# A change to a kernel

A Trainium2 kernel in raw Bass. Each change is traced through the code before it is run; then its result is given, and at the end why.

## The inputs

From the reference program:

~~~python
D_MODEL = 1024
BATCH = 1
SEQ = 256
DEPTH = 1
D_MIX = D_MODEL
ATTN_WIDTH = D_MIX // 2
CONV_WIDTH = D_MIX - ATTN_WIDTH
N_HEADS = 8
HEAD_DIM = ATTN_WIDTH // N_HEADS
CONV_KERNEL = 31
MOBA_BLOCK = 256
MOBA_TOPK = 3
Q_CHUNK = 64
ROPE_THETA = 10000.0
D_FF = -(-8 * D_MODEL // (3 * 256)) * 256
EPS = 1e-6
D_IN = 3 * ATTN_WIDTH + 2 * CONV_WIDTH
DEPTH_2 = 2
CHUNK = 64
Q_BLOCK = 128
N_MIXERS = 2
N_HEADS_2 = 16
HEAD_DIM_2 = 64
D_ATT = N_HEADS_2 * HEAD_DIM_2
SSM_GROUP = 16
D_SSM = D_MODEL
N_GROUPS = D_SSM // SSM_GROUP
STATE = 64
_FF_RAW = -(-8 * D_MODEL // 3)
D_FF_2 = -(-_FF_RAW // 256) * 256
N_FOX = (DEPTH_2 + 1) // 2
N_S5 = DEPTH_2 // 2
DT_MIN = 1e-3
DT_MAX = 1e-1
_drawn_inputs = setup_inputs
def setup_inputs(seed=0):
    out = dict(first_inputs(seed))
    for name, value in second_inputs(seed + 1).items():
        if name != "x":
            out[name + "_2"] = value
    return out
def setup_inputs(seed=0):
    import zlib
    import numpy as np
    out = dict(_drawn_inputs(seed))
    spreads = {}
    factors = {'norm1_g': 3.243,
     'glu_b': 3.31,
     'q_norm_g': 8.0,
     'k_norm_g': 8.0,
     'conv_ln_g': 3.288,
     'conv_ln_b': 3.356,
     'norm2_g': 2.704,
     'fox_q_gain_2': 4.9,
     'fox_k_gain_2': 4.862,
     's5_lam_re_2': 200.0,
     'mix_post_gain_2': 12.055,
     'ffn_pre_gain_2': 7.476,
     'ffn_post_gain_2': 42.208,
     's5_log_dt_2': 54.784,
     's5_lam_im_2': 50.032,
     's5_b_re_2': 64.0,
     's5_b_im_2': 64.0,
     's5_c_re_2': 64.0,
     's5_c_im_2': 64.0}
    for name, (base, spread) in spreads.items():
        noise = np.random.default_rng([zlib.crc32(name.encode()), seed]).standard_normal(out[name].shape)
        drawn = base * np.exp(spread * noise) if base else spread * noise
        out[name] = jnp.asarray(drawn.astype(out[name].dtype))
    for name, factor in factors.items():
        out[name] = (out[name] * factor).astype(out[name].dtype)
    return out
~~~

## The kernel

This version passes the check below. Parts that the changes do not touch are left out, as marked.

~~~python
import math
from contextlib import ExitStack
import numpy as np
import concourse.bass as bass
from concourse import mybir
F32 = mybir.dt.float32
F32R = mybir.dt.float32r
BF16 = mybir.dt.bfloat16
ACT = mybir.ActivationFunctionType
ALU = mybir.AluOpType
AX = mybir.AxisListType
P = 128
TOK = 256
RT = TOK // P
D = 1024
KT = D // P
# ... lines 17 to 29 left out
SC = 16
T = 8
NCH = TOK // T
GB = 4
NBLK = NG // GB
UNIT = 2048
RAW = 4
RING = 2
NEG = -3.0e38
NORMS = ("n1", "q", "k", "ln", "f1", "fp", "blk0", "blk1", "blk2", "blk3", "pm0", "f2", "pf0", "s", "pm1", "f3", "pf1")
NORM_COUNTS = {st: 1 if st in ("q", "k", "ln") or st[:3] == "blk" else RT for st in NORMS}
class Program:
# ... lines 42 to 46 left out
    KINDS = {
        "nat_ready": (("n1", "ao", "f1", "fp", "fo", "f2", "s", "f3"), 2),
        "transposed": (("n1", "ao", "f1", "fp", "fo", "f2", "s", "f3"), 8),
        "high_ready": (("n1", "ao", "f1", "fp", "fo", "f2", "s", "yg", "f3"), 8),
        "act_ready": (("n1", "ao", "f1", "fp", "fo", "f2", "s", "yg", "f3"), 8),
        "squares": (("n1", "f1", "fp", "pm0", "f2", "pf0", "s", "pm1", "f3", "pf1"), 2),
        "head_sums": (("q", "k", "ln", "blk0", "blk1", "blk2", "blk3"), 1),
        "var": (NORMS, NORM_COUNTS), "rstd": (NORMS, NORM_COUNTS),
        "first": (("o1", "f1", "o2", "f2", "o3", "f3"), 1),
        "x_ready": (("f1", "fp", "pm0", "pf0", "pm1", "pf1"), 2),
        "normed": (("pm0", "pf0", "pm1", "pf1"), 2),
        "sq": (("q", "k", "blk0", "blk1", "blk2", "blk3"), 2),
        "silu": (("f1", "f2", "f3"), FP), "prod": (("f1", "f2", "f3"), FP),
        "ghigh": (("f1", "f2", "f3"), FP), "glow": (("f1", "f2", "f3"), FP),
# ... lines 61 to 74 left out
    def sem(self, name):
        shared, _ = self.resolve(name)
        if shared not in self.sems:
            self.sems[shared] = self.ctx.enter_context(self.nc.semaphore(shared))
        return self.sems[shared]
    def past(self, name, value):
        return self.sem(name), self.resolve(name)[1] + value
    def plan_units(self):
# ... lines 83 to 113 left out
        ffn("f1", io["w_gate"][0], io["w_up"][0], io["w_down"][0])
# ... lines 115 to 119 left out
        ffn("f2", io["ffn_w_gate_2"][0], io["ffn_w_up_2"][0], io["ffn_w_down_2"][0])
# ... lines 121 to 123 left out
        ffn("f3", io["ffn_w_gate_2"][1], io["ffn_w_up_2"][1], io["ffn_w_down_2"][1])
    def place(self):
# ... lines 126 to 179 left out
        self.BB1, self.BB2 = pen("BB1", [P, NG, SC]), pen("BB2", [P, NG, SC])
        self.C12 = pen("C12", [P, 2, NG, SC])
        self.C1, self.C2 = self.C12[:, 0], self.C12[:, 1]
        self.F1, self.F2 = pen("F1", [P, NG, T + 1]), pen("F2", [P, NG, T + 1])
        self.G1, self.G2 = pen("G1", [P, NG, T]), pen("G2", [P, NG, T])
        pen = Pen(W0)
        self.rtb = pen("rtb", [P, 2, GB, T, SC])
        self.ob = pen("ob", [P, 2, GB, T + 1, SC])
        self.otmp = pen("otmp", [P, GB, T + 1, SC])
        self.rsb = pen("rsb", [P, 2, GB, P])
        self.ksb = pen("ksb", [P, 2, 2 * P])
        pen = Pen(W0)
        self.Bri = pen("Bri", [P, 2, NG, SC])
        self.btmp = pen("btmp", [P, NG, SC])
        self.AR, self.AI = pen("AR", [P, NG, T + 1]), pen("AI", [P, NG, T + 1])
# ... lines 195 to 238 left out
        self.Uall = pen("Uall", [P, 16, 4, NCH])
# ... lines 240 to 243 left out
        self.uT = self.nat[:].rearrange("p h (t j c) -> p h t j c", t=T, j=4)
        self.TTab = at("TTab", [P, NG, P], F32, R0)
        self.sgT, self.yoT = (at(n, [P, KT, TOK], F32, R0 + 8192 * i) for i, n in enumerate(("sgT", "yoT")))
        self.yoH, self.yoL = (at(n, [P, KT, TOK], F32R, R0 + 8192 * i) for i, n in ((2, "yoH"), (3, "yoL")))
        self.ygT = at("ygT", [P, KT, TOK], F32, self.where["Uall"])
        self.V = at("Vst", [P, NG, NCH], F32, self.where["actH"])
        self.W = at("Wst", [P, NG, NCH], F32, self.where["actL"])
        self.Ur = at("Ur", [P, 16, T, SC], F32, self.where["actL"])
        self.Vc = at("Vc", [P, 16, P], F32, self.where["actL"])
        self.Ysb = at("Ysb", [P, T, 16, SC], F32, self.where["CT"])
        self.ctmp1 = at("ctmp1", [P, NG, 16], F32, self.where["Uall"])
        self.ctmp2 = at("ctmp2", [P, NG, 16], F32, self.where["Uall"] + 4096)
# ... lines 256 to 258 left out
        self.Kd = dr("K_dram", [P, NBLK, 2 * P])
# ... lines 260 to 262 left out
    def load_unit(self, sp, n0, view, it=0):
        n = n0 + 4 * it
        if n0 >= RAW:
            sp.wait_ge(self.lo_done, n - RAW + 1)
        k = view.shape[1]
        dst = self.wraw[:, n0 % RAW, :].rearrange("p (k c) -> p k c", k=k)
        sp.dma_start(dst, view).then_inc(self.landed[n0 % RAW], 16)
    def split_high(self, act, n0, it=0):
# ... lines 271 to 275 left out
    def split_low(self, dve, n0, it=0):
# ... lines 277 to 280 left out
    def mm_features(self, pe, n0, bank, it=0, ready=None, order=range(KT)):
# ... lines 282 to 313 left out
    def mm_k_pair(self, pe, n0, base, xh, xl, k0, kn, waits=(), step=1, first=None):
# ... lines 315 to 342 left out
    def pe_turn(self, pe, st, banks, n=KT, scaled=True):
        def one(kt, r):
            out = self.tp_spot(kt, banks)[:, r * P:(r + 1) * P]
            cols = slice(kt * P, (kt + 1) * P)
            if scaled:
                return pe.matmul(out, self.x[:, r, cols], self.rdiag[:, r, :], start=True, stop=True)
            return pe.transpose(out, self.nat[:, r, cols], self.ident[:])
        early = len(banks) if scaled else 0
        for r in range(RT):
            pe.wait_ge(*self.past(st + "_nat_ready", r + 1))
            for kt in range(early):
                last = one(kt, r)
                if r == RT - 1:
                    last.then_inc(self.sem(st + "_transposed"), 1)
        for kt in range(early, n):
            if kt >= len(banks):
                pe.wait_ge(*self.past(st + "_act_ready", kt - len(banks) + 1))
            for r in range(RT):
                last = one(kt, r)
            last.then_inc(self.sem(st + "_transposed"), 1)
    def act_turn(self, act, st, banks, n=KT, gain=None):
        for kt in range(n):
            act.wait_ge(*self.past(st + "_transposed", kt + 1))
            g = 1.0 if gain is None else self.vec[:, gain + kt:gain + kt + 1]
            act.activation(self.actH[:, kt, :], self.tp_spot(kt, banks), ACT.Copy, scale=g)\
               .then_inc(self.sem(st + "_high_ready"), 1)
    def dve_turn(self, dve, st, banks, n=KT, gain=None):
        for kt in range(n):
            dve.wait_ge(*self.past(st + "_high_ready", kt + 1))
            hi = self.actH[:, kt, :].bitcast(F32)
            if gain is None:
                i = dve.tensor_tensor(self.actL[:, kt, :], self.tp_spot(kt, banks), hi, ALU.subtract)
            else:
                i = dve.scalar_tensor_tensor(self.actL[:, kt, :], self.tp_spot(kt, banks),
                                             self.vec[:, gain + kt:gain + kt + 1], hi, ALU.mult, ALU.subtract)
            i.then_inc(self.sem(st + "_act_ready"), 1)
    def act_squares(self, act, st, src, r, *ready):
        act.wait_ge(*ready)
        act.activation(self.nat[:, r, :], src, ACT.Square, accum_out=self.ss[:, r:r + 1])\
# ... lines 382 to 404 left out
    def dve_postnorm(self, dve, st, base, gain, gain_ready, gain_value):
        dve.wait_ge(*self.past(gain_ready, gain_value))
        g = gain[:].rearrange("p (a b) -> p a b", a=2)
# ... lines 408 to 417 left out
    def pe_pair(self, pe, st, n0, a, f0, it=0, f_step=0, ready=None):
# ... lines 419 to 425 left out
    def act_pair(self, act, st, n0, a, f0, it=0, f_step=0):
# ... lines 427 to 434 left out
        dst = self.gH[:, bass.ds(2 * f, 2), :] if f_step else self.gH[:, 2 * f:2 * f + 2, :]
        act.activation(dst, self.prod[:].rearrange("p (a b) -> p a b", a=2), ACT.Copy)\
           .then_inc(self.sem(st + "_ghigh"), 1)
    def dve_pair(self, dve, st, n0, a, f0, it=0, f_step=0):
# ... lines 439 to 452 left out
    def over_pairs(self, eng, one, prep=None):
# ... lines 454 to 456 left out
        with eng.Fori(0, (FP - 1) // 2) as it:
# ... lines 458 to 494 left out
    def pool_prep(self, pool, b0, it=0, step=0):
        b = b0 + step * it
        half = b0 // 2 + it if step else b0 // 2
        done = self.sem("prep_pool")
# ... lines 499 to 502 left out
        g = bass.ds(GB * b, GB) if step else slice(GB * b, GB * b + GB)
        def times(out, f, w, n):
            return pool.tensor_tensor(out, f[:, g, :].unsqueeze(3).to_broadcast([P, GB, n, SC]),
                                      w[:, g, :].unsqueeze(2).to_broadcast([P, GB, n, SC]), ALU.mult)
        if b0 > 0:
            pool.wait_ge(done, 6 * b)
        r, o, t = self.rtb[:, s], self.ob[:, s], self.otmp
        times(r, self.G1, self.BB1, T).then_inc(done, 1)
        times(t[:, :, 0:T, :], self.G2, self.BB2, T).then_inc(done, 1)
        pool.wait_ge(done, 6 * b + 2)
        pool.tensor_tensor(r, r, t[:, :, 0:T, :], ALU.add).then_inc(done, 1)
        times(o, self.F1, self.C1, T + 1).then_inc(done, 1)
        pool.wait_ge(done, 6 * b + 3)
        times(t[:], self.F2, self.C2, T + 1).then_inc(done, 1)
        pool.wait_ge(done, 6 * b + 5)
        pool.tensor_tensor(o, o, t[:], ALU.add).then_inc(done, 1)
    def pe_prep(self, pe, a, b0, it=0, step=0):
# ... lines 520 to 525 left out
        for i in range(GB):
# ... lines 527 to 529 left out
        for i in range(GB):
            last = pe.matmul(self.ps[32 * i:32 * i + 32, a + 3, 0:P],
                             self.rtb[:, s, i, T - 2:T, :].rearrange("p t c -> p (t c)"),
                             self.ob[:, s, i, 0:T, :].rearrange("p t c -> p (t c)"), start=True, stop=True)
        last.then_inc(self.sem("prep_kmul"), 1)
    def act_prep(self, act, a, b0, it=0, step=0):
# ... lines 536 to 540 left out
        act.activation(self.rsb[:, s], self.ps[:, a + 2, :].rearrange("p (i c) -> p i c", i=GB), ACT.Copy)\
# ... lines 542 to 546 left out
        g = bass.ds(GB * b, GB) if step else slice(GB * b, GB * b + GB)
        stored = self.sem(f"prep_stored{s}")
        act.dma_start(self.Rd[:, g, :], self.rsb[:, s]).then_inc(stored, 16)
        act.dma_start(self.Kd[:, bass.ds(b, 1) if step else slice(b, b + 1), :], self.ksb[:, s:s + 1])\
           .then_inc(stored, 16)
        act.dma_start(self.Od[:, g, :].rearrange("p g (t c) -> p g t c", c=SC),
                      self.ob[:, s, :, 1:T + 1, :]).then_inc(stored, 16)
# ... lines 554 to 621 left out
    def pe_heads(self, pe, st, src, heads, ready, value, banks, first_fill):
        pe.wait_ge(*self.past(ready, value))
        w = src.shape[-1]
        for f in range((heads[1] - heads[0]) // 2):
# ... lines 626 to 628 left out
            for i in range(2):
                for r in range(RT):
                    c = (2 * i + r) * P
                    last = pe.transpose(self.ps[0:w, banks[n % 2], c:c + P], src[:, r, heads[0] + 2 * f + i, :],
                                        self.ident[:])
            last.then_inc(self.sem(st + "_heads_in"), 1)
    def act_heads(self, act, st, dst, heads, banks, first_fill):
        w = dst.shape[0]
        for f in range((heads[1] - heads[0]) // 2):
# ... lines 638 to 640 left out
            act.activation(dst[:, h:h + 2, :], self.ps[0:w, banks[n % 2], :].rearrange("p (h t) -> p h t", h=2),
                           ACT.Copy).then_inc(self.sem(st + "_heads_out"), 1)
class Chain:
    def __init__(self, eng, sem):
        self.eng, self.sem, self.n = eng, sem, 0
# ... lines 646 to 649 left out
    def wait(self, n=None):
        self.eng.wait_ge(self.sem, self.n if n is None else n)
# ... lines 652 to 750 left out
def pool_s5_inputs(m, c, pool):
    s = m.small
    pool.wait_ge(*m.past("b_in", 16))
    z = [s[n][:].unsqueeze(2).to_broadcast([P, NG, SC]) for n in ("zr", "zi")]
# ... lines 755 to 759 left out
def pool_s5_powers(m, c, pool):
    powers(c, pool, m.AR, m.AI, (m.small["ar"][:], m.small["ai"][:]), m.atmp, m.atmp2, T + 1)
    pool.memset(m.zero1[:], 0.0).then_inc(m.sem("powers"), 1)
def s5_power_tables(m):
    up, dn = slice(0, 64), slice(64, 128)
    rev = slice(T - 1, None, -1)
    parts = []
    for out, top, sign_t, bottom, sign_b, ks in (
            (m.F1, m.AR, 1.0, m.AI, -1.0, slice(0, T + 1)), (m.F2, m.AI, -1.0, m.AR, -1.0, slice(0, T + 1)),
# ... lines 769 to 771 left out
def pool_s5_phases(m, c, pool):
# ... lines 773 to 775 left out
    while n < T:
# ... lines 777 to 779 left out
        c.step(pool.tensor_tensor(t[3], mg, mg, ALU.mult))
        c.wait()
        c.step(pool.tensor_tensor(cr, t[0], t[1], ALU.subtract))
        c.step(pool.tensor_scalar(ci, t[2], 2.0, None, ALU.mult))
        c.step(pool.tensor_copy(mg, t[3]))
        c.wait()
        n *= 2
    powers(c, pool, m.CT, m.ST, (cr, ci), m.ctmp1, m.ctmp2, NCH)
    c(pool.tensor_scalar(m.ST[64:128, :, :], m.ST[64:128, :, :], -1.0, None, ALU.mult))
    c.step(pool.memset(m.D0[:, :, 0:1], 0.0))
    c.step(pool.tensor_copy(m.D0[:, :, 1:NCH], mg.unsqueeze(2).to_broadcast([P, NG, NCH - 1])))
# ... lines 791 to 796 stand in the diff
def build(nc, io, out):
    with ExitStack() as ctx:
        m = Program(nc, ctx, io)
        sem, ps, first = m.sem, m.ps, m.first
        nmax, rsum, rinv = m.nmax, m.rsum, m.rinv
        block = ctx.enter_context(nc.Block())
        X_IN = io["x"][0]
        @block.sync
        def _(sp):
            for r in range(RT):
                sp.dma_start(m.x[:, r, :], X_IN[r * P:(r + 1) * P, :]).then_inc(sem(f"x_in{r}"), 16)
            def ffn(st, wg, wu):
                n = first[st + ".up"]
                def pair(n0, c, it):
                    for i, w in enumerate((wg, wu)):
                        v = w[:, bass.ds(c, 256)] if it is not None else w[:, c:c + 256]
                        m.load_unit(sp, n0 + i, v.rearrange("(k p) c -> p k c", p=P), 0 if it is None else it)
                pair(n, 0, None)
                with sp.Fori(0, (FP - 1) // 2) as it:
                    for j in range(2):
                        pair(n + 2 + 2 * j, 256 * (1 + j) + 512 * it, it)
                return n + 2 * FP
            n = 0
            starts = {first["f1.up"]: ("f1", io["w_gate"][0], io["w_up"][0]),
                      first["f2.up"]: ("f2", io["ffn_w_gate_2"][0], io["ffn_w_up_2"][0]),
                      first["f3.up"]: ("f3", io["ffn_w_gate_2"][1], io["ffn_w_up_2"][1])}
            while n < len(m.units):
                if n in starts:
                    n = ffn(*starts[n])
# ... lines 826 to 835 stand in the diff
                sp.wait_ge(*m.past("pf1_x_ready", r + 1))
                sp.dma_start(out[0, r * P:(r + 1) * P, :], m.x[:, r, :]).then_inc(sem("stored"), 16)
            sp.wait_ge(*m.past("stored", 16 * RT))
        @block.gpsimd
        def _(pool):
            c = pool_constants(m, pool)
            m.pool_rstd(pool, "n1", D, "n1_squares")
            pool.wait_ge(*m.past("qk_in", 16 * 2))
            for i in (0, 2):
                c(pool.tensor_scalar(m.qkg[:, i, :], m.qkg[:, i, :], HD ** -0.5, None, ALU.mult))
            for i in range(2):
# ... lines 847 to 860 left out
            def conv(k0, k1):
                acc = m.cacc[:, 2, :]
                for k in range(k0, k1):
                    w = m.taps[:, 4 * k + 2:4 * k + 3].to_broadcast([P, TOK])
                    src, out = m.hpad[:, 2, k:k + TOK], acc if k == 0 else m.ctmp[:]
                    c(pool.tensor_tensor(out, src, w, ALU.mult))
# ... lines 867 to 881 left out
            m.pool_rstd(pool, "f1", D, "f1_squares")
# ... lines 883 to 893 left out
            m.pool_rstd(pool, "fp", D, "fp_squares")
# ... lines 895 to 905 left out
            m.pool_rstd(pool, "f2", D, "f2_squares")
# ... lines 907 to 911 left out
                g = slice(16 * j, 16 * j + 16)
                pool.tensor_tensor(m.V[:, g, :], m.V[:, g, :], m.CT[:, g, :], ALU.mult).then_inc(sem("vc"), 1)
            for j in range(4):
                pool.wait_ge(*m.past("zs_done", j + 1))
                g = slice(16 * j, 16 * j + 16)
                pool.tensor_tensor(m.W[:, g, :], m.W[:, g, :], m.CT[:, g, :], ALU.mult).then_inc(sem("zc"), 1)
            m.pool_rstd(pool, "pm1", D, "pm1_squares")
            m.pool_rstd(pool, "f3", D, "f3_squares")
            m.pool_rstd(pool, "pf1", D, "pf1_squares")
        @block.tensor
        def _(pe):
# ... lines 923 to 929 stand in the diff
                if name == "v":
                    pe.wait_ge(*m.past("glu", 4))
                for h in range(2):
                    m.mm_half_k(pe, first[name] + h, banks, h)
            m.pe_heads(pe, "a1", m.qn[:].rearrange("p r (h d) -> p r h d", d=HD), (0, H1), "q_ready", 2, (2, 3), 0)
            m.pe_heads(pe, "a1", m.kn[:].rearrange("p r (h d) -> p r h d", d=HD), (0, H1), "k_ready", 2, (2, 3),
                       H1 // 2)
            pe.wait_ge(*m.past("a1_heads_out", H1))
            pe.wait_ge(*m.past("v_out", 2))
            def conv_and_norm(i):
                h, part = divmod(i, 3)
# ... lines 941 to 959 left out
                                             start=(j == 0), stop=(j == 3))
                    last.then_inc(sem("ln_second"), 1)
            m.pe_attention(pe, "a1", (0, H1), m.qt, m.kt1, m.vn, m.p1, m.pt1, (4, 5), (6, 7),
                           lambda r, h: ps[:, r, h * HD:(h + 1) * HD], conv_and_norm)
            m.pe_turn(pe, "ao", (0, 1, 2), n=4, scaled=False)
            n = first["o1"]
            ao = (("ao_act_ready", 1),)
            m.mm_k_pair(pe, n, 4, m.actH, m.actL, 0, KT, ao)
            pe.wait_ge(*m.past("ln_diag", 2))
            pe.matmul(ps[:, 3, 0:TOK], m.ones[:], m.diag[:], start=True, stop=True).then_inc(sem("ln_spread"), 1)
            m.mm_k_pair(pe, n + 1, 4, m.actH, m.actL, 2, KT, (("ao_act_ready", 3),))
# ... lines 971 to 980 stand in the diff
                for k in range(KT):
                    xh, xl = m.actH[:, k, r * P:(r + 1) * P], m.actL[:, k, r * P:(r + 1) * P]
                    o = ps[:, 0, H2 * r:H2 * r + H2]
                    pe.matmul(o, xh, m.wfH[:, k, :], start=(k == 0), stop=False)
                    pe.matmul(o, xh, m.wfL[:, k, :], start=False, stop=False)
                    last = pe.matmul(o, xl, m.wfH[:, k, :], start=False, stop=(k == KT - 1))
            last.then_inc(sem("f_done"), 1)
            n = first["fox"]
            for i, banks in enumerate(((4, 5), (6, 7), (4, 5))):
                if i == 2:
                    pe.wait_ge(*m.past("fox_out", 2))
# ... lines 992 to 1018 left out
                if i % 3 == 2:
                    return
                i = i // 3 * 2 + i % 3
                if i == 0:
                    pe.wait_ge(*m.past("half_out", 2))
                if i == 8:
                    pe.wait_ge(*m.past("fox_out", 14))
                m.mm_quarter(pe, n + 12 + i // 4, (4, 5), i // 4 % 2, i % 4)
            m.pe_attention(pe, "a2", (8, 16), m.qt2, m.kt2, m.va, m.p2, m.pt2, (0, 1), (2, 3),
                           lambda r, h: ps[:, 6 + r, (h - 8) * HD:(h - 7) * HD], others_b)
            m.pe_turn(pe, "fo", (0, 1, 2, 3), scaled=False)
            for i in range(4):
# ... lines 1031 to 1040 stand in the diff
            pe.wait_ge(*m.past("ut_d", 2))
            for h in range(2):
                for t in range(T):
                    i = T * h + t
                    last = pe.transpose(ps[:, 4 + i // 4, (i % 4) * P:(i % 4 + 1) * P],
                                        m.uT[:, h, t, :, :].rearrange("p j c -> p (j c)"), idn[:])
                    if i % 4 == 3:
                        last.then_inc(sem("u_chunked"), 1)
            for q in range(16):
                if q % 8 == 0:
                    pe.wait_ge(*m.past("ur_a", q // 8 + 1))
                    pe.wait_ge(*m.past("ur_d", q // 8 + 1))
# ... lines 1053 to 1059 left out
            for q in range(16):
                for j in range(4):
                    last = pe.matmul(ps[32 * j:32 * j + 32, 4 + q // 4, (q % 4) * P:(q % 4 + 1) * P],
                                     m.Uall[:, q, j, :], m.RTab[:, 16 * j + q, :], start=True, stop=True)
# ... lines 1064 to 1066 left out
                if q % 4 == 0:
                    pe.wait_ge(*m.past("vc_a" if q % 8 == 0 else "vc_d", q // 8 + 1))
                last = pe.transpose(ps[:, q // 4, (q % 4) * P:(q % 4 + 1) * P], m.Vc[:, q, :], idn[:])
                if q % 4 == 3:
                    last.then_inc(sem("v_turned"), 1)
            def swap(j, src, bank, ready, value, done):
                pe.wait_ge(*m.past(ready, value))
                pe.matmul(ps[:, bank, :], m.swap[:],
                          src[:, 16 * j:16 * j + 16, :].rearrange("p g c -> p (g c)"), start=True, stop=True)\
                  .then_inc(sem(done), 1)
            pe.wait_ge(*m.past("vo_a", 2))
            for j in range(4):
# ... lines 1079 to 1091 stand in the diff
            for h in range(2):
                pe.wait_ge(*m.past("y_out_a", h + 1))
                pe.wait_ge(*m.past("y_out_d", h + 1))
                for t in range(T):
                    i = T * h + t
                    last = pe.transpose(ps[:, 4 + i // 4, (i % 4) * P:(i % 4 + 1) * P],
                                        m.Ysb[:, t, 8 * h:8 * h + 8, :].rearrange("p q c -> p (q c)"), idn[:])
                last.then_inc(sem("y_turned"), 1)
            for i in range(4):
                m.mm_features(pe, first["glu"] + i, i, ready="yg_act_ready" if i == 0 else None,
                              order=Y_ORDER)
            for i in range(4):
# ... lines 1104 to 1110 stand in the diff
            s5 = {k: v[:] for k, v in m.small.items()}
            for t, name in ((m.vectors, "vectors"), (m.lamdt, "lamdt")):
                act.dma_start(t[:], io[name]).then_inc(sem(name + "_in"), 16)
            for r in range(RT):
# ... lines 1115 to 1121 stand in the diff
            act.dma_start(m.rope[:], io["rope"]).then_inc(sem("qk_in"), 16)
            act.dma_start(m.Bri[:], io["s5_b"]).then_inc(sem("b_in"), 16)
            act.dma_start(m.C12[:], io["s5_c"]).then_inc(sem("c_in"), 16)
            act.wait_ge(*m.past("lamdt_in", 16))
            act.activation(s5["dt"], s5["ldt"], ACT.Exp).then_inc(sem("dt"), 1)
            m.split_high(act, 2)
            m.split_high(act, 3)
            m.split_high(act, 4)
            for j in range(4):
                act.wait_ge(m.used, first["u"] + 3 + j // 2)
                act.activation(m.csig[:, j, :], ps[:, 2 + j // 2, (j % 2) * TOK:(j % 2 + 1) * TOK], ACT.Sigmoid,
                               bias=m.vec[:, GLUB + 4 + j:GLUB + 5 + j]).then_inc(sem("sig"), 1)
# ... lines 1134 to 1178 left out
            m.act_turn(act, "ao", (0, 1, 2), n=4)
            act.wait_ge(*m.past("powers", 1))
            for out, src, sign in s5_power_tables(m)[:4]:
                act.activation(out, src, ACT.Copy, scale=sign).then_inc(sem("tables_a"), 1)
            m.split_high(act, 12)
            act.wait_ge(*m.past("ln_second", 1))
            act.wait_ge(*m.past("ln_normed", 1))
            def cv_high(j):
                act.wait_ge(*m.past("cv_silu", j + 1))
                act.activation(m.actH[:, 4 + j, :], m.csq[:, j, :], ACT.Copy).then_inc(sem("cv_high"), 1)
            for j in range(4):
                act.activation(m.csq[:, j, :], m.cacc[:, j, :], ACT.Silu, scale=m.vec[:, LNG + j:LNG + j + 1],
                               bias=m.vec[:, LNB + j:LNB + j + 1]).then_inc(sem("cv_silu"), 1)
                if j > 0:
                    cv_high(j - 1)
            cv_high(3)
            m.split_high(act, 13)
# ... lines 1196 to 1202 stand in the diff
                m.act_squares(act, "fp", m.x[:, r, :], r, *m.past("fp_x_ready", r + 1))
            for i in range(2):
                act.wait_ge(*m.past(f"prep_stored{i}", 48 * (NBLK // 2) + 1))
            act.dma_start(m.wf[:], io["fox_w_in_2"][0][:, 4 * D:4 * D + H2].rearrange("(k p) c -> p k c", p=P))\
               .then_inc(sem("wf_in"), 16)
# ... lines 1208 to 1214 stand in the diff
            act.wait_ge(*m.past("f_abs", 1))
            act.activation(m.fl[:, 2], m.fl[:, 1], ACT.Exp, scale=-1.0).then_inc(sem("f_exp"), 1)
            act.wait_ge(*m.past("f_exp", 1))
            act.activation(m.fl[:, 3], m.fl[:, 2], ACT.Ln, bias=1.0).then_inc(sem("f_ln"), 1)
            n = first["fox"]
            def block_out(i, banks):
                act.wait_ge(m.used, n + 2 * i + 2)
                half = i // 3 if i < 6 else i - 6
                for r in range(RT):
                    b = ps[:, banks[r], :]
                    if i < 6 and i % 3 < 2:
# ... lines 1226 to 1228 left out
                    else:
                        f, dst = (ACT.Copy, m.va) if i < 6 else (ACT.Sigmoid, m.ga)
                        act.activation(dst[:, r, 512 * half:512 * half + 512], b, f).then_inc(sem("fox_out"), 1)
# ... lines 1232 to 1251 left out
                for j in units_done(h):
                    if j % 2 == 1:
                        block_out(j // 2, (6, 7) if h < 8 else (4, 5))
                        block_squares(j // 2)
                    m.split_high(act, n + j + 2)
                if h == 7:
                    m.act_heads(act, "a2", m.kt2, (8, 16), (2, 3), 8)
                    m.act_heads(act, "a2", m.qt2, (8, 16), (2, 3), 12)
            m.act_turn(act, "fo", (0, 1, 2, 3))
            n = first["o2"]
            for i in range(3):
# ... lines 1263 to 1269 stand in the diff
            m.act_norms(act, "pf0", "s", 0, "f2_first", n)
            act.dma_start(m.RTab[:], m.Rd).then_inc(sem("r_in"), 16)
# ... lines 1272 to 1278 stand in the diff
                   .then_inc(sem("yo_high"), 1)
            m.split_high(act, n + 1)
            for i in range(4):
                if i % 2 == 0:
                    act.wait_ge(m.used, n + i + 1)
                    act.activation(m.uT[:, :, :, i, :], ps[:, i, :].rearrange("p (h c t) -> p h t c", h=2, t=T),
                                   ACT.Copy).then_inc(sem("ut_a"), 1)
                if i < 3:
                    m.split_high(act, n + 2 + i)
            for h in range(2):
                act.wait_ge(*m.past("u_chunked", 2 * h + 1))
# ... lines 1290 to 1292 left out
            for b in range(2):
                act.wait_ge(*m.past("u_turned", b + 1))
                act.activation(m.Uall[:, 4 * b:4 * b + 4, :, :],
                               ps[:, b, :].rearrange("p (q j c) -> p q j c", q=4, j=4), ACT.Copy)\
                   .then_inc(sem("u_out_a"), 1)
            for b in (0, 2):
                act.wait_ge(*m.past("v_done", b + 1))
                act.activation(m.Vc[:, 4 * b:4 * b + 4, :], ps[:, 4 + b, :].rearrange("p (q s) -> p q s", q=4),
                               ACT.Copy).then_inc(sem("vc_a"), 1)
            for b in (0, 2):
                act.wait_ge(*m.past("v_turned", b + 1))
# ... lines 1304 to 1309 stand in the diff
                act.activation(m.Ysb[:, :, 4 * b:4 * b + 4, :].rearrange("p t q c -> p q t c"),
                               ps[:, b, :].rearrange("p (q t c) -> p q t c", q=4, t=T), ACT.Copy)\
                   .then_inc(sem("y_out_a"), 1)
            for i, kt in enumerate(Y_ORDER + (None,)):
                if kt is not None:
                    act.wait_ge(*m.past("y_sum", i + 1))
                    act.activation(m.ygT[:, kt, :], m.ygT[:, kt, :], ACT.Gelu_apprx_tanh).then_inc(sem("gelu"), 1)
                if i > 0:
                    act.wait_ge(*m.past("gelu", i))
                    act.activation(m.actH[:, Y_ORDER[i - 1], :], m.ygT[:, Y_ORDER[i - 1], :], ACT.Copy)\
                       .then_inc(sem("yg_high_ready"), 1)
            n = first["glu"]
            for i in range(4):
                act.wait_ge(m.used, n + i + 1)
                act.activation(m.sgT[:, 2 * i:2 * i + 2, :], ps[:, i, :].rearrange("p (k t) -> p k t", k=2), ACT.Sigmoid)\
                   .then_inc(sem("glu_sig"), 1)
                m.split_high(act, n + 2 + i)
                if i > 0:
                    yo_high(i - 1)
            yo_high(3)
            n = first["o3"]
# ... lines 1331 to 1337 stand in the diff
        @block.vector
        def _(dve):
            c = Chain(dve, sem("dve_chain"))
            s5 = {k: v[:] for k, v in m.small.items()}
# ... lines 1342 to 1348 stand in the diff
                dve.wait_ge(*m.past("sig", j + 1))
                dve.scalar_tensor_tensor(m.hpad[:, j, TAPS - 1:], ps[:, j // 2, (j % 2) * TOK:(j % 2 + 1) * TOK],
                                         m.vec[:, GLUB + j:GLUB + j + 1], m.csig[:, j, :], ALU.add, ALU.mult)\
                   .then_inc(sem("glu"), 1)
            m.split_low(dve, 5)
            dve.wait_ge(*m.past("angle", 1))
            dve.scalar_tensor_tensor(s5["ab"], s5["thr"], -1.0, s5["thr"], ALU.mult, ALU.max)\
               .then_inc(sem("abs_angle"), 1)
            taps_left = [(k, j) for k in range(TAPS) for j in range(2)]
            steps = {}
            def conv(count):
                for _ in range(min(count, len(taps_left))):
                    k, j = taps_left.pop(0)
                    w = m.taps[:, 4 * k + j:4 * k + j + 1]
                    src = m.hpad[:, j, k:k + TOK]
                    if k == 0:
                        if j == 0:
                            dve.wait_ge(*m.past("glu", 4))
                        i = dve.tensor_scalar(m.cacc[:, j, :], src, w, m.vec[:, DWB + j:DWB + j + 1], ALU.mult, ALU.add)
                    else:
                        c.wait(steps[j])
                        i = dve.scalar_tensor_tensor(m.cacc[:, j, :], src, w, m.cacc[:, j, :], ALU.mult, ALU.add)
# ... lines 1371 to 1436 left out
            m.dve_turn(dve, "ao", (0, 1, 2), n=4)
# ... lines 1438 to 1442 left out
            for out, src, sign in s5_power_tables(m)[4:]:
                dve.tensor_scalar(out, src, sign, None, ALU.mult).then_inc(sem("tables_d"), 1)
# ... lines 1445 to 1447 left out
            m.split_low(dve, 12)
            for j in range(4):
                dve.wait_ge(*m.past("cv_high", j + 1))
                dve.tensor_tensor(m.actL[:, 4 + j, :], m.csq[:, j, :], m.actH[:, 4 + j, :].bitcast(F32),
                                  ALU.subtract).then_inc(sem("conv_low"), 1)
            m.split_low(dve, 13)
            m.split_low(dve, 14)
            def residual(st, base, first, used):
                for r in range(RT):
                    dve.wait_ge(*(m.past(first, 1) if r == 0 else (m.used, used)))
                    xr = m.x[:, r, :].rearrange("p (a b) -> p a b", a=2)
# ... lines 1459 to 1471 stand in the diff
            dve.wait_ge(*m.past("f_done", 1))
            dve.wait_ge(*m.past("fb_in", 16))
            c(dve.tensor_tensor(m.fl[:, 0], ps[:, 0, 0:2 * H2].rearrange("p (r h) -> p r h", r=2),
                                m.fb[:].unsqueeze(1).to_broadcast([P, RT, H2]), ALU.add))
            dve.scalar_tensor_tensor(m.fl[:, 1], m.fl[:, 0], -1.0, m.fl[:, 0], ALU.mult, ALU.max)\
               .then_inc(sem("f_abs"), 1)
            dve.wait_ge(*m.past("f_ln", 1))
            dve.scalar_tensor_tensor(m.fl[:, 1], m.fl[:, 0], 0.0, m.fl[:, 3], ALU.min, ALU.subtract)\
               .then_inc(sem("logf"), 1)
            def head_sums(blk):
                st = f"blk{blk}"
# ... lines 1483 to 1525 left out
            def half_out(half, banks, done):
# ... lines 1527 to 1529 left out
                for r in range(RT):
                    dve.tensor_tensor(m.nat[:, r, 64 * h0:64 * h0 + 512].rearrange("p (h d) -> p h d", d=HD),
                                      ps[:, banks[r], :].rearrange("p (h d) -> p h d", d=HD),
                                      rinv[:, r, h0:h0 + 8].unsqueeze(2).to_broadcast([P, 8, HD]), ALU.mult)\
                       .then_inc(sem(done), 1)
            second = False
            m.dve_attention(dve, "a2", (0, 8), m.pt2, nmax, (0, 1), (2, 3), others)
            half_out(0, (4, 5), "half_out")
            second = True
            m.dve_attention(dve, "a2", (8, 16), m.pt2, nmax, (0, 1), (2, 3), others)
            half_out(1, (6, 7), "half_out")
            dve.wait_ge(*m.past("fox_out", 16))
            for r in range(RT):
                dve.wait_ge(*m.past("half_out", 3 + r))
# ... lines 1544 to 1564 stand in the diff
                    dve.wait_ge(m.used, n + i + 1)
                    dve.tensor_copy(m.uT[:, :, :, i, :], ps[:, i, :].rearrange("p (h c t) -> p h t c", h=2, t=T))\
                       .then_inc(sem("ut_d"), 1)
                if i < 3:
                    m.split_low(dve, n + 2 + i)
            for h in range(2):
                dve.wait_ge(*m.past("u_chunked", 2 * h + 2))
                dve.tensor_copy(m.Ur[:, 8 * h:8 * h + 8, 4:8, :].rearrange("p q t c -> p t q c"),
                                ps[:, 5 + 2 * h, :].rearrange("p (t q c) -> p t q c", t=4, q=8))\
                   .then_inc(sem("ur_d"), 1)
            for b in range(2, 4):
                dve.wait_ge(*m.past("u_turned", b + 1))
                dve.tensor_copy(m.Uall[:, 4 * b:4 * b + 4, :, :],
# ... lines 1578 to 1606 left out
            for b in (1, 3):
                dve.wait_ge(*m.past("y_done", b + 1))
                dve.tensor_copy(m.Ysb[:, :, 4 * b:4 * b + 4, :].rearrange("p t q c -> p q t c"),
                                ps[:, b, :].rearrange("p (q t c) -> p q t c", q=4, t=T)).then_inc(sem("y_out_d"), 1)
# ... lines 1611 to 1615 left out
            for i, kt in enumerate(Y_ORDER):
# ... lines 1617 to 1619 left out
                dve.scalar_tensor_tensor(m.ygT[:, kt, :].rearrange("p (c t) -> p t c", t=T), m.uT[:, h, :, j, :],
# ... lines 1621 to 1630 left out
                   .then_inc(sem("yo_low"), 1)
            n = first["glu"]
            for i in range(4):
                dve.wait_ge(*m.past("glu_sig", i + 1))
                t = slice(2 * i, 2 * i + 2)
                dve.tensor_tensor(m.yoT[:, t, :], m.ygT[:, t, :], m.sgT[:, t, :], ALU.mult).then_inc(sem("gated"), 1)
                m.split_low(dve, n + 2 + i)
                if i > 0:
                    yo_low(i - 1)
            yo_low(3)
            n = first["o3"]
            for i in range(1, 4):
# ... lines 1643 to 1649 stand in the diff
BIG = ["x", "w_in", "w_out", "w_gate", "w_up", "w_down", "fox_w_in_2", "fox_b_f_2", "fox_w_out_2", "s5_w_in_2",
       "s5_w_glu_2", "s5_w_out_2", "mix_post_gain_2", "ffn_post_gain_2", "ffn_w_gate_2", "ffn_w_up_2",
       "ffn_w_down_2"]
def rope_table():
    pos = np.arange(TOK, dtype=np.float32)
    inv = np.float32(10000.0) ** (-np.arange(0, HD, 2, dtype=np.float32) / np.float32(HD))
    ang = pos[:, None] * inv[None, :]
    cos, sin = np.cos(ang), np.sin(ang)
    table = np.stack([np.concatenate([cos, cos], 1), np.concatenate([-sin, sin], 1)], 1).astype(np.float32)
    return table.reshape(RT, P, 2, HD).transpose(1, 0, 2, 3)
def lay_out(inputs):
    a = {name: np.asarray(inputs[name]) for name in inputs}
    pieces = lambda v: v.reshape(-1, P).T
# ... lines 1663 to 1669 left out
    arrays["lamdt"] = np.stack([twice(a["s5_lam_re_2"][0].T), twice(a["s5_lam_im_2"][0].T),
# ... lines 1671 to 1688 left out
~~~

## The check

Each version is built for the chip and then run in the instruction-level simulator with its race detector on. The run must end, and the outputs must be finite and agree with the reference within bounds. A version can fail by a data race, a semaphore race, a deadlock, NaN or inf, wrong values, a read of memory that it has not written, or a refusal by the build. The simulator fills memory that was never written with NaN and refuses most reads of bytes that still belong to an earlier tile.

## Change 1, to the kernel above

~~~diff
--- before.py
+++ after.py
@@ -791,6 +791,11 @@
     c.wait()
     pool.memset(m.zero1[:], 0.0).then_inc(m.sem("phases"), 1)
 N1, N2, MIXPRE, FFNPRE, GLUB, DWB, LNG, LNB, SKIP = 0, 8, 16, 32, 48, 56, 60, 64, 68
+def load_kernels(m, eng, quad, done):
+    src = m.Kd.rearrange("(i h c) (j q) w -> h q c j i w", i=GB, h=2, q=4)[1, quad]
+    for t in range(T):
+        dst = m.TTab[SC * t:SC * t + SC, 16 * quad:16 * quad + 16, :].rearrange("c (j i) w -> c j i w", j=4)
+        eng.dma_start(dst, src[:, :, :, P - SC * t:2 * P - SC * t]).then_inc(m.sem(done), 16)
 def units_done(h):
     done = lambda h: 6 + 3 * h // 4 if h <= 8 else 12 + (h - 8) // 2
     return range(done(h), done(h + 1))
@@ -826,10 +831,8 @@
                 else:
                     if n == first["o3"] + 1:
                         sp.wait_ge(*m.past("v_done", 4))
-                        for t in range(T):
-                            sp.dma_start(m.TTab[SC * t:SC * t + SC].rearrange("c (b i) w -> c b i w", i=GB),
-                                         m.Kd.rearrange("(i h c) b w -> h c b i w", i=GB, h=2)[
-                                             1, :, :, :, P - SC * t:2 * P - SC * t]).then_inc(sem("t_in"), 16)
+                        for q in range(2):
+                            load_kernels(m, sp, q, "t_in_sp")
                     m.load_unit(sp, n, m.units[n][0])
                     n += 1
             for r in range(RT):
@@ -923,7 +926,7 @@
             idn = m.ident
             pe.wait_ge(*m.past("consts", 1))
             m.keep_warm(pe, 7, 8)
-            m.pe_turn(pe, "n1", (4, 5, 6, 7))
+            m.pe_turn(pe, "n1", (4, 5, 6, 7, 2, 3))
             for i in range(4):
                 m.mm_features(pe, first["u"] + i, i, ready="n1_act_ready" if i == 0 else None)
             for name, banks in (("q", (4, 5)), ("k", (6, 7)), ("v", (0, 1))):
@@ -971,10 +974,10 @@
             m.mm_k_pair(pe, n + 2, 4, m.actH, m.actL, 4, KT, (("conv_low", 1),))
             m.mm_k_pair(pe, n + 3, 4, m.actH, m.actL, 6, KT, (("conv_low", 3),), first="o1_first")
             m.keep_warm(pe, 3, 8)
-            m.pe_turn(pe, "f1", (0, 1, 2, 3))
+            m.pe_turn(pe, "f1", (0, 1, 2, 3, 6, 7))
             m.pe_ffn(pe, "f1", 4, prep=True)
             m.keep_warm(pe, 4)
-            m.pe_turn(pe, "fp", (0, 1, 2, 3))
+            m.pe_turn(pe, "fp", (0, 1, 2, 3, 4, 5))
             pe.wait_ge(*m.past("fp_act_ready", KT))
             pe.wait_ge(*m.past("wf_split", 2))
             for r in range(RT):
@@ -1031,10 +1034,10 @@
                 m.mm_k_pair(pe, first["o2"] + i, 4, m.actH, m.actL, 2 * i, KT,
                             (("fo_act_ready", 2 * i + 1),), first="o2_first" if i == 3 else None)
             m.keep_warm(pe, 3)
-            m.pe_turn(pe, "f2", (0, 1, 2, 3))
+            m.pe_turn(pe, "f2", (0, 1, 2, 3, 6, 7))
             m.pe_ffn(pe, "f2", 4)
             m.keep_warm(pe, 7)
-            m.pe_turn(pe, "s", (4, 5, 6, 7))
+            m.pe_turn(pe, "s", (4, 5, 6, 7, 2, 3))
             for i in range(4):
                 m.mm_features(pe, first["s"] + i, i, ready="s_act_ready" if i == 0 else None)
             pe.wait_ge(*m.past("ut_a", 2))
@@ -1079,13 +1082,14 @@
                 swap(j, m.V, 4 + j, "vo_d", 2, "vs_done")
             for j in range(4):
                 swap(j, m.W, j, "scanned", j + 1, "zs_done")
-            pe.wait_ge(*m.past("t_in", 16 * T))
             pe.wait_ge(*m.past("o_in", 16))
             pe.wait_ge(*m.past("states", 4))
             for q in range(16):
+                if q % 4 == 0:
+                    pe.wait_ge(*m.past("t_in_sp" if q < 8 else "t_in_act", 16 * T * (q // 4 % 2 + 1)))
                 for j in range(4):
                     o = ps[32 * j:32 * j + 32, q // 4, (q % 4) * P:(q % 4 + 1) * P]
-                    pe.matmul(o, m.Uall[:, q, j, :], m.TTab[:, 16 * j + q, :], start=True, stop=False)
+                    pe.matmul(o, m.Uall[:, q, j, :], m.TTab[:, 16 * (q // 4) + 4 * j + q % 4, :], start=True, stop=False)
                     last = pe.matmul(o, m.X33[:, 16 * j + q, 0:NCH], m.OTab[:, 16 * j + q, :], start=False, stop=True)
                 if q % 4 == 3:
                     last.then_inc(sem("y_done"), 1)
@@ -1104,7 +1108,7 @@
                 m.mm_k_pair(pe, first["o3"] + i, 4, m.yoH, m.yoL, 2 * i, KT, (("yo_low", i + 1),), step=0,
                             first="o3_first" if i == 3 else None)
             m.keep_warm(pe, 3)
-            m.pe_turn(pe, "f3", (0, 1, 2, 3))
+            m.pe_turn(pe, "f3", (0, 1, 2, 3, 6, 7))
             m.pe_ffn(pe, "f3", 4)
         @block.scalar
         def _(act):
@@ -1115,7 +1119,7 @@
                 m.act_squares(act, "n1", m.x[:, r, :], r, *m.past(f"x_in{r}", 16))
             m.split_high(act, 0)
             act.wait_ge(*m.past("vectors_in", 16))
-            m.act_turn(act, "n1", (4, 5, 6, 7), gain=N1)
+            m.act_turn(act, "n1", (4, 5, 6, 7, 2, 3), gain=N1)
             m.split_high(act, 1)
             act.dma_start(m.qkg[:].rearrange("p a d -> p (a d)"), io["head_gains"].to_broadcast([P, 4 * HD]))\
                .then_inc(sem("qk_in"), 16)
@@ -1196,7 +1200,7 @@
             m.split_high(act, 14)
             for r in range(RT):
                 m.act_squares(act, "f1", m.x[:, r, :], r, *m.past("f1_x_ready", r + 1))
-            m.act_turn(act, "f1", (0, 1, 2, 3), gain=N2)
+            m.act_turn(act, "f1", (0, 1, 2, 3, 6, 7), gain=N2)
             m.split_high(act, 15)
             m.act_ffn(act, "f1", 4, prep=True)
             for r in range(RT):
@@ -1208,7 +1212,7 @@
             act.dma_start(m.fb[:], io["fox_b_f_2"].to_broadcast([P, H2])).then_inc(sem("fb_in"), 16)
             act.dma_start(m.gb[0][:], io["mix_post_gain_2"][0:1, :].to_broadcast([P, D])).then_inc(sem("gain0_in"), 16)
             act.dma_start(m.gb[1][:], io["ffn_post_gain_2"][0:1, :].to_broadcast([P, D])).then_inc(sem("gain1_in"), 16)
-            m.act_turn(act, "fp", (0, 1, 2, 3), gain=MIXPRE)
+            m.act_turn(act, "fp", (0, 1, 2, 3, 4, 5), gain=MIXPRE)
             act.wait_ge(*m.past("wf_in", 16))
             act.activation(m.wfH[:], m.wf[:], ACT.Copy).then_inc(sem("wf_high"), 1)
             m.split_high(act, first["fox"] + 1)
@@ -1263,7 +1267,7 @@
                 m.split_high(act, n + 2 + i)
             m.act_norms(act, "pm0", "f2", 4, "o2_first", n + 4)
             act.dma_start(m.gb[0][:], io["mix_post_gain_2"][1:2, :].to_broadcast([P, D])).then_inc(sem("gain0_in"), 16)
-            m.act_turn(act, "f2", (0, 1, 2, 3), gain=FFNPRE)
+            m.act_turn(act, "f2", (0, 1, 2, 3, 6, 7), gain=FFNPRE)
             m.split_high(act, n + 5)
             m.act_ffn(act, "f2", 4)
             n = first["s"]
@@ -1272,7 +1276,7 @@
             act.dma_start(m.OTab[:], m.Od).then_inc(sem("o_in"), 16)
             act.wait_ge(*m.past("pf0_normed", 2))
             act.dma_start(m.gb[1][:], io["ffn_post_gain_2"][1:2, :].to_broadcast([P, D])).then_inc(sem("gain1_in"), 16)
-            m.act_turn(act, "s", (4, 5, 6, 7), gain=MIXPRE + 8)
+            m.act_turn(act, "s", (4, 5, 6, 7, 2, 3), gain=MIXPRE + 8)
             def yo_high(i):
                 act.wait_ge(*m.past("gated", i + 1))
                 act.activation(m.yoH[:, 2 * i:2 * i + 2, :], m.yoT[:, 2 * i:2 * i + 2, :], ACT.Copy)\
@@ -1304,6 +1308,8 @@
                 act.activation(m.V[:].rearrange("p (j q) c -> p q j c", j=4)[:, 4 * b:4 * b + 4],
                                ps[:, b, :].rearrange("p (q j c) -> p q j c", q=4, j=4), ACT.Copy)\
                    .then_inc(sem("vo_a"), 1)
+            for q in range(2, 4):
+                load_kernels(m, act, q, "t_in_act")
             m.split_high(act, n + 5)
             for b in (0, 2):
                 act.wait_ge(*m.past("y_done", b + 1))
@@ -1331,7 +1337,7 @@
             for i in range(1, 4):
                 m.split_high(act, n + 1 + i)
             m.act_norms(act, "pm1", "f3", 4, "o3_first", n + 4)
-            m.act_turn(act, "f3", (0, 1, 2, 3), gain=FFNPRE + 8)
+            m.act_turn(act, "f3", (0, 1, 2, 3, 6, 7), gain=FFNPRE + 8)
             m.split_high(act, n + 5)
             m.act_ffn(act, "f3", 4)
             m.act_norms(act, "pf1", None, 0, "f3_first", len(m.units))
@@ -1342,7 +1348,7 @@
             m.dve_scale(dve, "n1")
             m.split_low(dve, 0)
             dve.wait_ge(*m.past("vectors_in", 16))
-            m.dve_turn(dve, "n1", (4, 5, 6, 7), gain=N1)
+            m.dve_turn(dve, "n1", (4, 5, 6, 7, 2, 3), gain=N1)
             for i in range(1, 5):
                 m.split_low(dve, i)
             for j in range(4):
@@ -1459,13 +1465,13 @@
                     dve.tensor_tensor(xr, xr, m.acc_row(base, r), ALU.add).then_inc(sem(st + "_x_ready"), 1)
             residual("f1", 4, "o1_first", m.first["o1"] + 4)
             m.dve_scale(dve, "f1")
-            m.dve_turn(dve, "f1", (0, 1, 2, 3), gain=N2)
+            m.dve_turn(dve, "f1", (0, 1, 2, 3, 6, 7), gain=N2)
             m.split_low(dve, 15)
             m.dve_ffn(dve, "f1", 4)
             n = first["fox"]
             residual("fp", 0, "f1_first", n)
             m.dve_scale(dve, "fp")
-            m.dve_turn(dve, "fp", (0, 1, 2, 3), gain=MIXPRE)
+            m.dve_turn(dve, "fp", (0, 1, 2, 3, 4, 5), gain=MIXPRE)
             dve.wait_ge(*m.past("wf_high", 1))
             dve.tensor_tensor(m.wfL[:], m.wf[:], m.wfH[:].bitcast(F32), ALU.subtract).then_inc(sem("wf_split"), 2)
             m.split_low(dve, n + 1)
@@ -1544,21 +1550,21 @@
                 dve.wait_ge(*m.past("fo_gated", r + 1))
                 t = m.nat[:, r, 512:D]
                 dve.tensor_tensor(t, t, m.ga[:, r, 512:D], ALU.mult).then_inc(sem("fo_nat_ready"), 1)
+            m.dve_turn(dve, "fo", (0, 1, 2, 3))
             for j in units_done(15):
                 m.split_low(dve, n + j + 2)
-            m.dve_turn(dve, "fo", (0, 1, 2, 3))
             n = first["o2"]
             for i in range(3):
                 m.split_low(dve, n + 2 + i)
             m.dve_postnorm(dve, "pm0", 4, m.gb[0], "gain0_in", 16)
             m.dve_scale(dve, "f2")
-            m.dve_turn(dve, "f2", (0, 1, 2, 3), gain=FFNPRE)
+            m.dve_turn(dve, "f2", (0, 1, 2, 3, 6, 7), gain=FFNPRE)
             m.split_low(dve, n + 5)
             m.dve_ffn(dve, "f2", 4)
             m.dve_postnorm(dve, "pf0", 0, m.gb[1], "gain1_in", 16)
             n = first["s"]
             m.dve_scale(dve, "s")
-            m.dve_turn(dve, "s", (4, 5, 6, 7), gain=MIXPRE + 8)
+            m.dve_turn(dve, "s", (4, 5, 6, 7, 2, 3), gain=MIXPRE + 8)
             m.split_low(dve, n + 1)
             for i in range(4):
                 if i % 2 == 1:
@@ -1643,7 +1649,7 @@
                 m.split_low(dve, n + 1 + i)
             m.dve_postnorm(dve, "pm1", 4, m.gb[0], "gain0_in", 32)
             m.dve_scale(dve, "f3")
-            m.dve_turn(dve, "f3", (0, 1, 2, 3), gain=FFNPRE + 8)
+            m.dve_turn(dve, "f3", (0, 1, 2, 3, 6, 7), gain=FFNPRE + 8)
             m.split_low(dve, n + 5)
             m.dve_ffn(dve, "f3", 4)
             m.dve_postnorm(dve, "pf1", 0, m.gb[1], "gain1_in", 32)
~~~

### Trace

1. The hunks in order.
 - New `load_kernels(m, eng, quad, done)`: eight DMAs per quad from `Kd` to `TTab` slots `16*quad..16*quad+15`, each adding 16 to `done`.
 - SP at `first["o3"] + 1`: quads 0 and 1 on `t_in_sp`, replacing eight DMAs on `t_in`.
 - PE turns `n1` and `s`: banks (4,5,6,7) become (4,5,6,7,2,3). `f1`, `f2`, `f3`: (0,1,2,3) become (0,1,2,3,6,7). `fp`: (0,1,2,3,4,5).
 - PE output loop: the wait on `t_in` goes; waits every four `q` on `t_in_sp` or `t_in_act`; new `TTab` index.
 - Act: matching bank tuples; quads 2 and 3 loaded on `t_in_act` after the `vo_a` copies.
 - DVE: matching bank tuples; `dve_turn` of `fo` moved before `split_low` for `units_done(15)`.

2. Index map of `load_kernels`. `Kd` is [128, 16, 256]. Partition (i h c) is 4x2x16; the block axis splits as b = 4j + q. `[1, quad]` leaves [c, j, i, w], and the group is 4b + i = 16j + 4·quad + i. It lands in slot 16·quad + 4j + i. PE reads slot `16 * (q // 4) + 4 * j + q % 4`, whose group is 16j + 4(q//4) + q%4 = 16j + q. Trip q=0, j=0: slot 0, group 0. q=6, j=2: slot 16+8+2=26, group 32+4+2=38=16·2+6. q=15, j=3: slot 63, group 63. The window `P - SC * t:2 * P - SC * t` runs from 128:256 at t=0 to 16:144 at t=7, inside 256. Shapes are [16, 4, 4, 128] on both sides. The map is right, and partitions stay in dim 0 of the SBUF side.

3. Six-bank turns. In `pe_turn`, `early` is 6; kt=6 waits `act_ready` 1 and kt=7 waits 2. Assuming `tp_spot` (left out) cycles through `banks`, these are banks[0] and banks[1], free because `act_ready` follows DVE's read, which follows `high_ready` and so Act's read. All six stages have the same tuple on PE, Act and DVE.

4. Can an early write destroy a live accumulator? For `f1`, `residual("f1", 4, ...)` reads the second row of the accumulator, apparently banks 6 and 7. At r=0 PE already writes columns 0:128 of banks 6 and 7, having only `f1_nat_ready` 1. That increment comes from `dve_scale`, which stands after both residual rows on DVE. The Trainium skill calls the VectorE queue strict FIFO, and says a next operation does not normally start before the pipe empties; both reads precede the increment. The body of `dve_scale` is left out. For `f2`, `s` and `f3`, `dve_postnorm` likewise stands ahead of the scale on DVE, and its normalisation needs Act's squares of each row. For `fp`, banks 4 and 5 were pair banks, whose results feed the products finished before `f1_first` and the residual. For `n1`, banks 2 and 3 hold nothing yet.

5. Later users of the extra banks. After `n1` and `s`, `mm_features` writes banks 0 to 3, bank 2 at i=2. The first feature unit contracts all eight k tiles with `ready="n1_act_ready"`, so banks 2 and 3 are read by then. After `fp`, `pe.wait_ge(*m.past("fp_act_ready", KT))` precedes fox's banks 4 and 5. After `f1`, the FFN's first contraction needs all eight tiles too; its wait lines are left out.

6. Does the moved `dve_turn` of `fo` deadlock? `done(15)` = 12+7//2 = 15 and `done(16)` = 16, so j=15 and the unit is n+17, which is o2+1. Act splits its high part before `act_turn`. The PE turn waits only on `fo_nat_ready` and `fo_act_ready`. The first `mm_k_pair` of o2 uses unit n+16, split earlier. Loading n+17 needs `lo_done` n+14, and n+18 needs n+15. No cycle appears, and `split_low` still runs n+17 before n+18.

7. Is `TTab` overwritten too soon, or `Kd` read too soon? SP keeps `sp.wait_ge(*m.past("v_done", 4))`. Act issues quads 2 and 3 after `v_turned` b+1=3, and PE increments that after its whole RTab loop; the Trainium skill says matmuls complete in program order. Act waited earlier on both `prep_stored` semaphores, which cover the `Kd` stores, and SP inherits this through `r_in`, the RTab matmuls and `v_done`. The later writes of `sgT` and `yoT` over the same bytes come after the y matmuls. These accesses close.

8. Do the new waits prove that a quad landed? SP runs
`for q in range(2): load_kernels(m, sp, q, "t_in_sp")`
with no wait between, so sixteen DMAs are in flight on one semaphore: eight of quad 0 (128 in total), then eight of quad 1 (total 256). PE waits `16 * T * (q // 4 % 2 + 1)`: q=0 gives `t_in_sp` ≥ 128; q=4 gives ≥ 256; q=8 gives `t_in_act` ≥ 128; q=12 gives ≥ 256. The 256 waits take every increment and are sound.
The 128 waits are not. Seven DMAs of quad 0 (112) plus one of quad 1 (16) also reach 128, as do partial engine increments from both. Each quad-0 matmul reads all 128 partitions of its slot, hence all eight DMAs t=0..7.

9. Could queue order save it? The Trainium skill on DMA says completion is not FIFO per issuing engine, and that two DMAs in flight sharing a semaphore let the earlier threshold pass through the later DMA's increments. Destinations of all eight t have 16 partitions and the engines finish independently, so nothing orders quad 1 after quad 0 across the 16 engines. Does another semaphore intervene before q=0? `o_in` and `states` say nothing about quad 0: `o_in` was issued by Act, and `states` comes from the scan. Neither follows the SP loads. The removed `t_in` wait took 16·T, the sum of all eight increments, and had no such hole. Act's pair has the same fault at q=8, although PE time usually hides it.

10. Other semaphore uses printed here respect the rule: `landed[n0 % RAW]` and `prep_stored{s}` are per slot, and `x_in{r}` is per row. The semaphore count cannot be formed, since `resolve` and some names are left out.

11. Weighing. The index map, banks, reorder and overlay hold on the printed lines. The fault is the wait for 128 on `t_in_sp`, first met at q=0, and again on `t_in_act` at q=8: different increments can satisfy it. The values may well be right in one timing, but the detector judges order. A semaphore race report at the first such wait is the likely first failure; the unordered TTab read against the DMA write is the same fault seen as data. A pass would need the detector to treat one queue's DMAs as completing in order.

Verdict before the run: it fails with a semaphore race (chance of passing: 14 in 100).

### Result

The version failed with a semaphore race.

~~~text
SemaphoreRace: PE (I-4599) waits for semaphore $110 t_in_sp >= 128, which can be met by SP (I-387) (incremented it to 16), SP (I-388) (incremented it to 32), SP (I-389) (incremented it to 48), SP (I-390) (incremented it to 64), SP (I-391) (incremented it to 80), SP (I-392) (incremented it to 96), SP (I-393) (incremented it to 112), SP (I-394) (incremented it to 128) and also by SP (I-395) (incremented it to 144), SP (I-396) (incremented it to 160), SP (I-397) (incremented it to 176), SP (I-398) (incremented it to 192), SP (I-399) (incremented it to 208), SP (I-400) (incremented it to 224), SP (I-401) (incremented it to 240), SP (I-402) (incremented it to 256): on hardware the wait may pass after either.
~~~

## Trying a fix

Step 8 found this. The message's 16 to 128 are SP's quad 0 (I-387 to I-394), its 144 to 256 are quad 1 (I-395 to I-402). The q=8 wait on `t_in_act` repeats the slip. Each quad needs its own count; `x_in0` and `x_in1`, long idle, can carry quads 1 and 3.

~~~diff
--- before.py
+++ after.py
@@ -833,5 +833,5 @@
                         sp.wait_ge(*m.past("v_done", 4))
                         for q in range(2):
-                            load_kernels(m, sp, q, "t_in_sp")
+                            load_kernels(m, sp, q, ("t_in_sp", "x_in0")[q])
                     m.load_unit(sp, n, m.units[n][0])
                     n += 1
@@ -1087,5 +1087,6 @@
             for q in range(16):
                 if q % 4 == 0:
-                    pe.wait_ge(*m.past("t_in_sp" if q < 8 else "t_in_act", 16 * T * (q // 4 % 2 + 1)))
+                    pe.wait_ge(*m.past(("t_in_sp", "x_in0", "t_in_act", "x_in1")[q // 4],
+                                       16 * T + 16 * (q // 4 % 2)))
                 for j in range(4):
                     o = ps[32 * j:32 * j + 32, q // 4, (q % 4) * P:(q % 4 + 1) * P]
@@ -1310,5 +1311,5 @@
                    .then_inc(sem("vo_a"), 1)
             for q in range(2, 4):
-                load_kernels(m, act, q, "t_in_act")
+                load_kernels(m, act, q, ("t_in_act", "x_in1")[q - 2])
             m.split_high(act, n + 5)
             for b in (0, 2):
~~~

Each wait now takes every increment of its semaphore: 128 for quads 0 and 2, and 16 + 128 = 144 for quads 1 and 3. Act's `n1` waits count the first 16 of `x_in0` and `x_in1` before the reuse: Act issues quad 3 after its own waits, and SP issues quad 1 after `v_done`, which PE reaches only behind later work of Act, so the later increments are ordered after them. No semaphore is added. The risks are a left-out user of either name and a fault near the `f3` turn that the first one hid; both look small. Chance of passing: 86 in 100.

The patched version passed the check.

The run confirms that the race is gone and that `x_in0` and `x_in1` can carry quads 1 and 3; the patched version was not run on a chip. The patch cures the fault: each wait takes all that its quad adds, and no overlap is given up. "long idle" leans on left-out lines, as the forecast grants. The cost is two names that no longer tell what they count. The `t_in_act` part was not tested alone.

## Why change 1 failed

The rule is the Trainium skill's on DMA: completion is not FIFO per issuing engine, and two DMAs in flight on one semaphore can fill each other's count. A wait proves a batch landed only if every increment of its semaphore that it does not count is ordered after the wait or after the increments that it counts.

Before the change, one wait for `16 * T` on `t_in` took all eight increments.

A chip could be harmed: matmuls of quad 0 could read `TTab` rows that have not landed.

The trace in hindsight. The forecast was right, by the right cause. Steps 8 and 9 decided it, the one by the arithmetic of the partial count, the other by closing queue order. The second wait that step 8 named, on `t_in_act`, is mended in the patched version too. That version keeps the index map, the six-bank turns and the moved `dve_turn`, so its pass bears out steps 2 to 6 in the simulator only. Steps 3 to 5 rested on left-out lines of `tp_spot`, `dve_scale` and the FFN. How often quad 1 would overtake quad 0 on a chip is not run.

To carry over. When one block of DMAs is split into batches issued back to back on one semaphore, check that each wait takes every increment that is ordered neither after the wait nor after the increments it counts; a partial count needs a semaphore per batch, or a wait for the first batch before the next is issued.
